# A change to a kernel

A Trainium2 kernel in raw Bass. Each change is traced through the code before it is run; then its result is given, and at the end why.

## The inputs

From the reference program:

~~~python
D_MODEL = 1024
BATCH = 1
SEQ = 512
DEPTH = 2
N_MIXERS = 2
N_A_LAYERS = (DEPTH + 1) // 2
N_B_LAYERS = DEPTH // 2
HG_EXPAND = 128
HG_HEADS = D_MODEL // HG_EXPAND
HG_KDIM = HG_EXPAND
HG_VDIM = D_MODEL // HG_HEADS
HG_CHUNK = 32
ATT_HEAD_DIM = 128
ATT_HEADS = D_MODEL // ATT_HEAD_DIM
DILATED_GROUPS = ((128, 1), (512, 4), (2048, 16))
N_GROUPS = len(DILATED_GROUPS)
ATT_QKV_COLS = N_GROUPS * 3 * ATT_HEADS * ATT_HEAD_DIM
ROPE_THETA = 500000.0
ROPE_DIM = ATT_HEAD_DIM // 4
D_FF = -(-(8 * D_MODEL) // (3 * 256)) * 256
NORM_EPS = 1e-6
ATT_HEADS_2 = 8
ATT_KV_HEADS = 2
ATT_HEAD_DIM_2 = 64
ATT_GROUP = ATT_HEADS_2 // ATT_KV_HEADS
WINDOW = 128
ATT_BLOCK = 128
ROPE_DIM_2 = ATT_HEAD_DIM_2 // 4
M_HEADS = 4
M_QK_DIM = 64
M_V_DIM = 128
M_CHUNK = 64
D_FF_2 = 4 * D_MODEL
EPS = 1e-6
ATT_Q_W = ATT_HEADS_2 * ATT_HEAD_DIM_2
ATT_KV_W = ATT_KV_HEADS * ATT_HEAD_DIM_2
M_QK_W = M_HEADS * M_QK_DIM
M_V_W = M_HEADS * M_V_DIM
D_IN = sum(IN_WIDTHS)
def setup_inputs(seed=0):
    out = dict(first_inputs(seed))
    for name, value in second_inputs(seed + 1).items():
        if name != "x":
            out[name + "_2"] = value
    return out
def setup_inputs(seed=0):
    import zlib
    import numpy as np
    out = dict(_drawn_inputs(seed))
    spreads = {}
    factors = {'norm_mix_2': 6.487,
     'att_q_norm_2': 8.0,
     'att_k_norm_2': 8.0,
     'att_sinks_2': 34.363,
     'm_head_norm_2': 8.0,
     'norm_ffn_2': 3.713}
    for name, (base, spread) in spreads.items():
        noise = np.random.default_rng([zlib.crc32(name.encode()), seed]).standard_normal(out[name].shape)
        drawn = base * np.exp(spread * noise) if base else spread * noise
        out[name] = jnp.asarray(drawn.astype(out[name].dtype))
    for name, factor in factors.items():
        out[name] = (out[name] * factor).astype(out[name].dtype)
    return out
~~~

## The kernel

This version passes the check below. Parts that the changes do not touch are left out, as marked.

~~~python
import concourse.bass as bass
import numpy as np
from concourse import mybir
from contextlib import ExitStack
F32 = mybir.dt.float32
F32R = mybir.dt.float32r
BF16 = mybir.dt.bfloat16
U16 = mybir.dt.uint16
I32 = mybir.dt.int32
ACT = mybir.ActivationFunctionType
ALU = mybir.AluOpType
AX = mybir.AxisListType.X
P = 128
S = 512
D = 1024
KT = D // P
TB = S // P
NEG = -1.0e30
EPS = 1e-6
HG_HEADS, HG_CHUNK = 8, 32
# ... lines 21 to 25 left out
SW_HEADS, SW_DIM = 8, 64
M_HEADS, M_CHUNK, M_DK = 4, 64, 64
FF2 = 4096
Z = {"q_a": 0, "k_a": 512, "v_a": 640, "q_m": 768, "k_m": 1024, "v_m": 1280, "o_m": 1792, "if": 2304, "gate": 2312}
ADA_BLOCKS = 12
ADA_FIRST = 4
SLOTS = 3
def constants():
# ... lines 34 to 39 left out
    mask32 = (s // HG_CHUNK == c // HG_CHUNK) & (s <= c)
# ... lines 41 to 50 left out
    first = {k: np.asarray(v, np.float32) for k, v in f.items()}
# ... lines 52 to 67 left out
    second = {k: np.asarray(v, np.float32) for k, v in g.items()}
# ... lines 69 to 96 left out
class Counts:
    def __init__(self, eng):
        self.eng, self.seen, self.given = eng, {}, {}
    def take(self, sem, n=1):
        self.seen[sem] = self.seen.get(sem, 0) + n
        self.eng.wait_ge(sem, self.seen[sem])
    def skip(self, sem, n):
        self.seen[sem] = self.seen.get(sem, 0) + n
    def at(self, sem):
        return self.seen.get(sem, 0)
    def give(self, ins, sem, n=1):
        ins.then_inc(sem, n)
        self.given[sem] = self.given.get(sem, 0) + n
    def made(self, sem, n):
        self.given[sem] = self.given.get(sem, 0) + n
    def own(self, sem):
        self.eng.wait_ge(sem, self.given[sem])
def gemm_plan():
    plan, order = {}, []
    def add(name, blocks, ktiles, evictor):
        chunks = -(-ktiles // 4)
        order.append(name)
        plan[name] = dict(blocks=blocks, chunks=chunks, ktiles=ktiles, evictor=evictor)
    def ffn1(l):
# ... lines 121 to 130 stand in the diff
    for p in range(4):
        add(f"at_qk{p}", 3, KT, "act")
    add("at_out", 2, KT, "dve")
    ffn1(1)
    for l in range(2):
# ... lines 136 to 146 left out
        g.update(c0=c, t0=t, inner0=inner, mine=freed[g["evictor"]], other=freed["dve" if g["evictor"] == "act" else "act"])
# ... lines 148 to 152 left out
def build(nc, a, out, where1, where2, where3, stop=None):
    plan, order, n_chunks = gemm_plan()
# ... lines 155 to 158 left out
    def sb(name, shape, dt=F32, stack=None):
        return (stack or ctx).enter_context(nc.sbuf_tensor(name, shape, dt))
    def sem(name):
        return ctx.enter_context(nc.semaphore(name))
    with ctx:
        hT = sb("hT", [P, KT, S])
        yT = sb("yT", [P, KT, S])
        u_hi, u_lo = sb("u_hi", [P, KT, S], F32R), sb("u_lo", [P, KT, S], F32R)
        w_hi = [sb(f"w_hi{i}", [P, 4, 512], F32R) for i in range(SLOTS)]
        with ExitStack() as room:
            raw = [sb(f"raw{i}", [P, 4, 512], F32, room) for i in range(SLOTS)]
        w_lo = [sb(f"w_lo{i}", [P, 4, 512], F32R) for i in range(SLOTS)]
        tmp = sb("tmp", [P, 8, S])
# ... lines 172 to 179 stand in the diff
            sel4, selk = sb("sel4", [P, 512], F32, room), sb("selk", [P, 2, P], F32, room)
        ada_raw = sb("ada_raw", [P, 2, 4, 512])
        ada_room = ExitStack()
        acc, mask32 = sb("acc", [P, 512], F32, ada_room), sb("mask32_sb", [P, P], F32, ada_room)
        with ExitStack() as room:
            hg_q, hg_f, hg_g = (sb(n, [P, 8, S], F32, room) for n in ("hg_q", "hg_f", "hg_g"))
            hg_v = sb("hg_v", [P, TB, D], F32, room)
            decay = sb("decay", [P, HG_HEADS, S // HG_CHUNK], F32, room)
# ... lines 188 to 210 left out
        hg_state = yT[:, 0:4, :].rearrange("p a (b c) -> p (a b) c", c=P)
# ... lines 212 to 220 left out
        G = ctx.enter_context(nc.psum_tensor("G", [P, 4, 512], F32))
        X = ctx.enter_context(nc.psum_tensor("X", [P, 4, 512], F32))
        s_raw = [sem(f"raw_landed{i}") for i in range(SLOTS)]
        s_hi, s_lo = sem("w_hi_ready"), sem("w_lo_ready")
        s_inner, s_tile = sem("inner_chunk_used"), sem("tile_summed")
        s_free = {"act": sem("act_freed_tile"), "dve": sem("dve_freed_tile")}
        s_in, s_con, s_con2 = sem("inputs_landed"), sem("masks_landed"), sem("rope_tables_landed")
        s_ada, s_ada_first = [sem("ada_landed0"), sem("ada_landed1")], sem("first_ada_landed1")
        s_astep, s_asum, s_mod = sem("ada_product_added"), sem("ada_summed"), sem("mod_ready")
        s_dve, s_act = sem("dve_order"), sem("act_order")
        s_sq, s_sqd, s_std = sem("square_ready"), sem("square_summed"), sem("std_ready")
        s_diag, s_spread = sem("rstd_on_diagonal"), sem("rstd_spread")
        s_yout, s_ysum, s_rstd = sem("half_y_copied"), sem("half_y_summed"), sem("rstd_ready")
        s_part, s_first, s_acc, s_mix = sem("half_tile_summed"), sem("first_square_ready"), sem("first_squares_added"), sem("mix_ready")
        s_h, s_n, s_uhi, s_u = sem("h_tile_ready"), sem("normed_tile_ready"), sem("u_hi_ready"), sem("u_ready")
        s_silu, s_ff, s_fhi, s_fr = sem("silu_ready"), sem("hidden_ready"), sem("hidden_hi_ready"), sem("hidden_split")
# ... lines 237 to 244 stand in the diff
        ws = {k: sem("window_" + k) for k in ("q_squares", "k_squares", "q_sums", "k_sums", "q_std", "k_std", "q_scaled", "q_rotated", "k_rotated", "k_spread", "k_ready",
                                              "scores", "maximum", "weights", "normalized", "transposed", "copied", "output", "done", "sinks")}
        s_gate = sem("gates_ready")
        at = {k: sem("attention_" + k) for k in ("rotated", "scores", "maximum", "weights", "transposed", "copied",
                                                 "output", "scaled", "output_transposed", "done")}
        s_rope1, s_res, s_out = sem("first_rope_done"), sem("result_ready"), sem("result_written")
# ... lines 251 to 260 left out
        LBC, HNG, MHN = 104, 112, 120
        NMIX, NFFN, QN, KN = 64, 80, 96, 98
        A1, C1, A2, C2 = 0, 8, 16, 24
        blk = lambda j: slice(j * P, (j + 1) * P)
# ... lines 265 to 287 left out
        def z_ended(T):
            if not 8 <= T - 1 < Z_TICKS:
                return None
            kind, b, s, m = z_tick(T - 1)
# ... lines 292 to 297 left out
            return 62 + 4 * h
        def heads_at(T, after):
            return [h for h in range(M_HEADS) if head_start(h) + after == T]
        def keys_of(i):
# ... lines 302 to 313 stand in the diff
        HEADS = set(TAILS.values())
        half = [slice(0, 256), slice(256, 512)]
        def half_tile(hf, m):
            return G[:, 2 * hf + m // 2, (m % 2) * 256:(m % 2) * 256 + 256]
# ... lines 318 to 344 left out
        def wait_used(eng, c):
            name, b, s = where_chunk[c]
            g = plan[name]
            if s < g["chunks"] - 1:
                eng.wait_ge(s_inner, g["inner0"] + b * (g["chunks"] - 1) + s + 1)
            else:
                eng.wait_ge(s_tile, g["t0"] + 4 * b + 4)
# ... lines 352 to 359 stand in the diff
                return one(a["attn_w_out"][0])
            if name == "at_v":
                return [(0, rows(a["attn_w_in"][0])[:, :, (b // 2) * 3 * D + 2 * D + (b % 2) * 512:][:, :, 0:512])]
            if name.startswith("at_qk"):
# ... lines 364 to 473 left out
        def _(act):
            n = Counts(act)
            sc = nc.scalar
            def split(name, b, s):
                g = plan[name]
                c = g["c0"] + b * g["chunks"] + s + 2
                if c >= n_chunks:
                    return
                slot = c % SLOTS
                act.wait_ge(s_raw[slot], landed(c))
                nk, w = extent(c)
                sc.copy(w_hi[slot][:, 0:nk, 0:w], raw[slot][:, 0:nk, 0:w]).then_inc(s_hi, 1)
            def linear(name, evict, after=None, bs=None):
                g = plan[name]
                for b in bs or blocks(name):
                    for s in range(g["chunks"] - 1):
                        split(name, b, s)
                    evict(g, b)
                    split(name, b, g["chunks"] - 1)
                    if after:
                        after(b)
            def evicted(g, b, m, *instructions):
                act.wait_ge(s_tile, b * 4 + (g["t0"] + m + 1))
                for f in instructions[:-1]:
                    f()
                instructions[-1]().then_inc(s_free["act"], 1)
# ... lines 500 to 517 left out
                    act.wait_ge(s_tile, g["t0"] + 4 + 2 * i + 2)
# ... lines 519 to 532 left out
                        act.wait_ge(s_tile, g["t0"] + m + 1)
# ... lines 534 to 670 left out
            def split_tiles(src, hi, s_done, ready=None):
                for k in range(KT):
                    if ready:
                        ready(k)
                    n.give(sc.copy(hi[:, k, :], src[:, k, :]), s_done)
# ... lines 676 to 678 left out
            for s in range(2):
                act.wait_ge(s_raw[s], 32)
                sc.copy(w_hi[s][:, :, :], raw[s][:, :, :]).then_inc(s_hi, 1)
            sc.sem_inc(s_free["act"], 4)
            def first_norm(l, q, ready, src):
                norm(ready, src)
                to_u(lambda k: mix[:, 32 * l + 16 * q + k:32 * l + 16 * q + k + 1],
# ... lines 686 to 712 stand in the diff
                    act.wait_ge(at["transposed"], t + 1)
                    nb, pt = w0 // P, att_pt[t % 2]
                    if i < TB - 1:
                        sc.copy(pt[:, 0:w0], X[:, 2, 0:w0])
                        ins = sc.copy(pt[0:32 * (i + 1), w0:w0 + 256], X[0:32 * (i + 1), 2, w0:w0 + 256])
# ... lines 718 to 720 left out
                for t in att_at(T, 1):
# ... lines 722 to 724 left out
                    sc.activation(att_p[t % 2][:, 0:w], X[:, t % 2, 0:w], ACT.Exp, bias=stat[:, c + 1:c + 2], scale=ATT_SCALE,
                                  accum_out=stat[:, c + 2:c + 3]).then_inc(at["weights"], 1)
                for t in att_at(T, 7):
                    if t % TB == TB - 1:
                        h = t // TB
                        act.wait_ge(at["output_transposed"], h + 1)
                        sc.copy(yT[:, h, :].rearrange("p (i a r) -> p i a r", i=TB, r=4), X[:, 3, :].rearrange("p (i r a) -> p i a r", i=TB, r=4)).then_inc(at["done"], 1)
# ... lines 732 to 748 left out
                    act.wait_ge(s_tile, plan["at_out"]["t0"])
# ... lines 750 to 771 left out
            def window(T, l):
# ... lines 773 to 776 left out
                for u in win_at(T, 1):
                    c = 12 * (u % 2)
                    n.take(ws["maximum"])
                    for a_ in range(2):
                        sc.activation(win_p[u % 2][:, 256 * a_:256 * a_ + 256], X[:, a_, 0:256], ACT.Exp,
                                      bias=stat[:, c + 2 + a_:c + 3 + a_], scale=SW_DIM ** -0.5, accum_out=stat[:, c + 4 + a_:c + 5 + a_])
# ... lines 783 to 829 left out
            def z_ticks(l):
                z_freed[0] = plan[f"z{l}"]["mine"] + 20
                for T in range(8, Z_TICKS):
# ... lines 833 to 838 left out
                        act.wait_ge(s_tile, plan[f"br{l}"]["t0"])
# ... lines 840 to 843 left out
                    if ended is not None and ended[0] != "br":
                        kind, b, m = ended
                        z_evict(l, kind, b, m)
                    kind, b, s, m = z_tick(T)
# ... lines 848 to 854 left out
            def z_evict(l, kind, b, m):
# ... lines 856 to 872 left out
                elif m < 2:
                    evicted(g, b, m, lambda: sc.copy(z_om[:, 2 + m, :], G[:, m, :]))
                else:
                    evicted(g, b, m, lambda: sc.activation(z_if[:, m - 2, :], G[0:4, m, :], ACT.Identity, bias=gbias[:, 2 * l + m - 2:2 * l + m - 1]))
# ... lines 877 to 897 stand in the diff
                    def gates(g, b):
                        for m in range(2):
                            act.wait_ge(s_tile, b * 4 + (g["t0"] + m + 1))
                            act.wait_ge(s_free["dve"], b * 4 + (g["mine"] - 1 + m))
                            sc.activation(fold(silu_g[:, m, :]), summed_tile(name, b, m), ACT.Silu).then_inc(s_silu, 1)
                        for m in range(2):
                            act.wait_ge(s_free["dve"], b * 4 + (g["mine"] + 3 + m))
                            sc.copy(hid_hi[:, b * 2 + m, :], hid_f[:, m, :]).then_inc(s_fhi, 1)
# ... lines 906 to 948 left out
        def _(dve):
            n = Counts(dve)
            v = nc.vector
            tt, ts, stt = v.tensor_tensor, v.tensor_scalar, v.scalar_tensor_tensor
            def link(ins):
                n.give(ins, s_dve)
                n.own(s_dve)
            def split(name, b, s):
                g = plan[name]
                c = g["c0"] + b * g["chunks"] + s + 2
                if c >= n_chunks:
                    return
                slot = c % SLOTS
                dve.wait_ge(s_hi, c + 1)
                nk, w = extent(c)
                tt(w_lo[slot][:, 0:nk, 0:w], raw[slot][:, 0:nk, 0:w], w_hi[slot][:, 0:nk, 0:w].bitcast(F32), ALU.subtract).then_inc(s_lo, 1)
            def linear(name, evict, after=None, bs=None):
                g = plan[name]
                for b in bs or blocks(name):
                    ada = ada_index(name, b)
                    for s in range(g["chunks"] - 1):
                        split(name, b, s)
                    if ada is not None:
                        ada_products(ada)
                    evict(g, b)
                    if ada is not None:
                        ada_add(ada)
                    split(name, b, g["chunks"] - 1)
                    if after is not None:
                        after(b)
            def evicted(g, b, m, f):
                dve.wait_ge(s_tile, b * 4 + (g["t0"] + m + 1))
# ... lines 981 to 988 stand in the diff
                        dve.wait_ge(s_ada_first, i * 16 + 16)
                    else:
                        dve.wait_ge(s_ada[1], i * 16 + (16 - 16 * ADA_FIRST))
                    for k in range(4):
                        c = cond[:, 4 * s + k:4 * s + k + 1]
                        if s == k == 0:
                            ins = ts(acc[:, :], ada_raw[:, 0, 0, :], c, None, ALU.mult)
                        else:
                            dve.wait_ge(s_astep, i * 8 + (4 * s + k))
                            ins = stt(acc[:, :], ada_raw[:, s, k, :], c, acc[:, :], ALU.mult, ALU.add)
                        ins.then_inc(s_astep, 1)
            def ada_add(i):
                dve.wait_ge(s_asum, i + 1)
                tt(mod[:, bass.ds(i * 4, 4)], X[:, 3, 0:4], cols_a[:, bass.ds(i * 4, 4)], ALU.add).then_inc(s_mod, 1)
# ... lines 1003 to 1017 left out
            def split_lo(src, hi, lo, s_done):
                for k in range(KT):
                    n.take(s_done)
                    n.give(tt(lo[:, k, :], src[:, k, :], hi[:, k, :].bitcast(F32), ALU.subtract), s_u)
            parts = [0]
            def boundary(name):
                g = plan[name]
                s0 = g["chunks"] - 2
                c0, summed = residual(name), name.startswith("ffn_out")
# ... lines 1027 to 1048 left out
                def reciprocal(hf):
                    n.take(s_std)
                    j = slice(2 * hf, 2 * hf + 2)
                    n.give(v.reciprocal(rstd[:, 1, j], rstd[:, 0, j]), s_rstd)
                def scaled(hf, i):
# ... lines 1054 to 1070 left out
                        dve.wait_ge(s_tile, g["t0"] + 4 + 2 * i + 2)
# ... lines 1072 to 1081 left out
                        dve.wait_ge(s_tile, g["t0"] + 4 + 2 * i + 2)
# ... lines 1083 to 1087 left out
                def normed(hf, k):
# ... lines 1089 to 1172 left out
            def mixing(l, q):
                m0, c0, g0 = 48 * l + 24 * q, 32 * l + 16 * q, 32 * l + 16 * q
                stt(mix[:, c0:c0 + 8], mod[:, m0 + 8:m0 + 16], 1.0, cols_b[:, g0:g0 + 8], ALU.add, ALU.mult)
                return stt(mix[:, c0 + 8:c0 + 16], mod[:, m0 + 16:m0 + 24], 1.0, cols_b[:, g0 + 8:g0 + 16], ALU.add, ALU.mult)
# ... lines 1177 to 1193 left out
            for s in range(2):
                dve.wait_ge(s_hi, s + 1)
                tt(w_lo[s][:, :, :], raw[s][:, :, :], w_hi[s][:, :, :].bitcast(F32), ALU.subtract).then_inc(s_lo, 1)
            ada_add(0)
            for i in range(1, ADA_FIRST):
                ada_products(i)
                if i == 1:
                    norm_tail()
                ada_add(i)
# ... lines 1203 to 1263 stand in the diff
                c_a = float(np.float32(6.28125))
                c_b = float((np.array([two_pi - c_a], np.float32).view(np.uint32) & np.uint32(0xFFFFF000)).view(np.float32)[0])
                c_c = float(np.float32(two_pi - c_a - c_b))
                magic = float(1.5 * 2 ** 23)
# ... lines 1268 to 1406 left out
            def k_end(h):
                pr = h // 2
                for j in range(TB):
                    ins = ts(tmp[:, 3, blk(j)], z_km[:, j, pr * P:(pr + 1) * P], mcol[:, 16 + 4 * j + h:17 + 4 * j + h], None, ALU.mult)
                n.give(ins, ms["k_end"])
# ... lines 1412 to 1458 left out
            def z_ticks(l):
                for T in range(8, Z_TICKS):
# ... lines 1461 to 1471 left out
                    kind, b, s, m = z_tick(T)
# ... lines 1473 to 1487 left out
            def copy_out(g, b):
                for m in range(4):
                    evicted(g, b, m, lambda: v.tensor_copy(yT[:, b * 4 + m, :], G[:, m, :]))
            def add_out(dst):
                def f(g, b):
                    for m in range(4):
# ... lines 1494 to 1506 stand in the diff
                        mixing(1, 0)
                        n.give(mixing(1, 1), s_mix)
                    elif name in ("at_out", "ffn_out11"):
                        v.sem_inc(s_mix, 1)
# ... lines 1511 to 1513 left out
                elif name.startswith("ffn_in"):
                    l, hf = int(name[-2]), int(name[-1])
                    fr, fhi, silu = n.at("fr"), n.at("fhi"), n.at("silu")
                    def product(g, b):
                        for m in range(2):
                            dve.wait_ge(s_silu, b * 2 + (silu + m + 1))
                            v.sem_inc(s_free["dve"], 1)
# ... lines 1521 to 1523 left out
                        for m in range(2):
                            dve.wait_ge(s_fhi, b * 2 + (fhi + m + 1))
                            dve.wait_ge(s_free["dve"], b * 4 + (g["mine"] + 3 + m))
                            tt(hid_lo[:, b * 2 + m, :], hid_f[:, m, :], hid_hi[:, b * 2 + m, :].bitcast(F32), ALU.subtract).then_inc(s_fr, 1)
# ... lines 1528 to 1580 left out
        def _(pe):
            n = Counts(pe)
            mm, tr = nc.tensor.matmul, nc.tensor.transpose
            def linear(name, x_hi, x_lo, tiles=None, x0=lambda b: 0, after=None, tick=None):
                g = plan[name]
                other = "dve" if g["evictor"] == "act" else "act"
                if name not in HEADS and name != "at_out":
                    pe.wait_ge(s_free[other], g["other"])
                for b in blocks(name):
                    if name in HEADS and b == 0:
                        head(name, x_hi, x_lo, tiles)
                    elif name in TAILS and b == 1:
                        tail(name, x_hi, x_lo)
                    else:
                        plain(name, b, x_hi, x_lo, tiles, x0, range(1 if name == "at_out" and b == 0 else 0, g["chunks"]), tick=tick)
                    ada = ada_index(name, b)
                    if ada is not None:
                        ada_sum(ada)
                    if after is not None:
                        after(b)
            OUT_TICKS = (100, 102, 104, 106)
            def plain(name, b, x_hi, x_lo, tiles, x0, chunks, ms=range(4), tick=None):
                g = plan[name]
                for s in chunks:
# ... lines 1605 to 1608 left out
                    for m in ms:
# ... lines 1610 to 1616 left out
                        for part in (spec if isinstance(spec, list) else [None]):
                            for k in range(nk):
# ... lines 1619 to 1622 left out
                                for iw, ix in PASSES:
                                    first = kk == 0 and (iw, ix) == (0, 0) and (part is None or part is spec[0])
# ... lines 1625 to 1717 left out
            def head(name, x_hi, x_lo, tiles):
                g = plan[name]
                other = "dve" if g["evictor"] == "act" else "act"
                kind = kind_before[name]
# ... lines 1722 to 1773 left out
            def ada_sum(i):
                pe.wait_ge(s_astep, i * 8 + 8)
                if not isinstance(i, int) or i > 0:
                    pe.wait_ge(s_mod, i)
                for q in range(4):
                    ins = mm(X[:, 3, q:q + 1], acc[:, blk(q)], ones[:, 0:1], start=True, stop=True, skip_group_check=True)
                ins.then_inc(s_asum, 1)
# ... lines 1781 to 1793 left out
            def transposes(out_bank, src, count, sem_, dst0=0):
                for j in range(count):
                    ins = tr(out_bank[:, blk(dst0 + j)], src(j), ident)
                if sem_ is not None:
                    n.give(ins, sem_)
                return ins
# ... lines 1800 to 1802 left out
            for k in range(KT):
                if k == 4:
                    n.take(s_h, 1)
                transposes((G if k < 4 else X)[:, k % 4, :], lambda j: x_view[:, j, blk(k)], TB, p2d)
            n.take(s_h, 7)
            ada_sum(0)
# ... lines 1809 to 1849 stand in the diff
                    pe.wait_ge(at["scaled"], t + 1)
                    if i == 0 and h:
                        pe.wait_ge(at["done"], h)
                    ins = tr(X[:, 3, blk(i)], att_o[t % 2], ident)
                    if i == TB - 1:
                        ins.then_inc(at["output_transposed"], 1)
                for t in att_at(T, 0):
# ... lines 1857 to 1861 left out
                    if t >= 2:
                        pe.wait_ge(at["scaled"], t - 1)
# ... lines 1864 to 2019 left out
            def u_ready():
                operand[name] = (s_u, n.at(s_u))
                n.skip(s_u, KT * (2 if name in HEADS else 1))
            n.skip(s_fr, 2)
            fr = [0]
            def token_tiles(b, m):
# ... lines 2026 to 2028 left out
            def z_tiles(b, m):
# ... lines 2030 to 2032 left out
                    return [(m, (0, 512), (0, 512))]
                if b == 3 and m < 2:
                    return [(2 * m + j, (0, 256), (256 * j, 256 * j + 256)) for j in range(2)]
                if b == 4 and m >= 2:
# ... lines 2037 to 2051 stand in the diff
                    if hf == 0:
                        u_ready()
                    linear(name, u_hi, u_lo)
                    operand[f"ffn_out{l}{hf}"] = (s_fr, n.at(s_fr))
                    n.skip(s_fr, FF1_TILES[hf])
# ... lines 2057 to 2098 left out
def make(nc, inputs, stop=None):
    first, second, m = constants()
# ... lines 2101 to 2104 left out
    arrays.update(in_con1=con1, in_con2=con2, in_masks=masks)
# ... lines 2106 to 2118 left out
~~~

## The check

Each version is built for the chip and then run in the instruction-level simulator with its race detector on. The run must end, and the outputs must be finite and agree with the reference within bounds. A version can fail by a data race, a semaphore race, a deadlock, NaN or inf, wrong values, a read of memory that it has not written, or a refusal by the build. The simulator fills memory that was never written with NaN and refuses most reads of bytes that still belong to an earlier tile.

## Change 1, to the kernel above

~~~diff
--- before.py
+++ after.py
@@ -121,10 +121,7 @@
         for half, n in enumerate(FF1_TILES):
             add(f"ffn_in{l}{half}", n // 2, KT, "dve")
             add(f"ffn_out{l}{half}", 2, n, "dve")
-    add("hg_q", 2, KT, "act")
-    add("hg_f", 2, KT, "act")
-    add("hg_v", 2, KT, "act")
-    add("hg_g", 2, KT, "act")
+    add("hg", 8, KT, "act")
     add("hg_out", 2, KT, "dve")
     ffn1(0)
     add("at_v", 6, KT, "act")
@@ -172,8 +169,9 @@
         con1 = sb("con1", [P, max(v[1] for v in where1.values())])
         cols_a, cols_b = sb("cols_a", [P, P]), sb("cols_b", [P, P])
         mod, mix, cond, lbc = sb("mod", [P, 96]), sb("mix", [P, 64]), sb("cond", [P, KT]), sb("lbc", [P, 3, KT])
-        sinks, gbias, stat = sb("sinks", [P, 16]), sb("gbias", [4, 4]), sb("stat", [P, 24])
-        rstd = sb("rstd", [P, 3, TB])
+        sinks, stat = sb("sinks", [P, 16]), sb("stat", [P, 24])
+        last_columns = sb("rstd_and_gate_bias", [P, 16])
+        rstd, gbias = last_columns[:, 0:3 * TB].rearrange("p (a j) -> p a j", a=3), last_columns[0:M_HEADS, 12:16]
         with ExitStack() as room:
             masks = sb("masks", [P, max(v[1] for v in where3.values())], U16, room)
             cosT, sinT = sb("cosT", [P, S], F32, room), sb("sinT", [P, S], F32, room)
@@ -237,8 +235,8 @@
         d2p, d2a = sem("dve_made_for_pe"), sem("dve_made_for_act")
         a2d, a2p = sem("act_made_for_dve"), sem("act_made_for_pe")
         p2d, p2a = sem("pe_made_for_dve"), sem("pe_made_for_act")
-        hs = {k: sem("hgrn_" + k) for k in ("scores", "masked", "k_end", "k_end_transposed", "k_end_copied", "updates",
-                                            "states", "output", "squares", "std", "normed", "transposed", "done")}
+        hs = {k: sem("hgrn_" + k) for k in ("logs", "sums", "decays", "ready", "scores", "masked", "k_end", "k_end_transposed", "k_end_copied", "updates",
+                                            "states", "output", "squares", "std", "normed", "transposed", "scaled", "done")}
         ms = {k: sem("mlstm_" + k) for k in ("softplus", "rows", "rows_exp", "columns", "columns_copied", "k_transposed", "k_copied", "exponents", "weights_exp",
                                              "q_alone", "k_end", "scores", "decay", "weights", "q_decayed", "updates", "states",
                                              "output", "squares", "variance", "std", "normed", "transposed", "done")}
@@ -302,12 +300,22 @@
             return (i - 1, i) if i else (0,)
         def m_bank(c):
             return (2, c // 2) if c % 2 else (c // 6, c // 2 % 3)
-        def decay_heads(name, b):
-            first = {"hg_f": -2, "hg_v": 2, "hg_g": 6}[name] + 2 * b
-            return range(first, first + 2) if 0 <= first < HG_HEADS else ()
+        HG, HG_TICKS = (("q", 0), ("f", 0), ("v", 0), ("f", 1), ("q", 1), ("v", 1), ("g", 0), ("g", 1)), 64
+        HG_LOGS, HG_SCANS, HG_EXPS, HG_READY = ((17, 18), (33, 35)), (19, 20, 36, 37), (20, 21, 37, 38), (21, 22, 41, 42)
+        HG_ADA = {ADA_FIRST: (1, 2, 4), ADA_FIRST + 1: (5, 6, 8), ADA_FIRST + 2: (9, 10, 12), ADA_FIRST + 3: (13, 14, 16),
+                  ADA_FIRST + 4: (17, 18, 20), ADA_FIRST + 5: (26, 27, 28), ADA_FIRST + 6: (31, 32, 33), ADA_FIRST + 7: (44, 45, 46)}
+        def hg_start(h):
+            return 24 + 5 * h if h < 4 else 31 + 4 * h
+        def hg_back(h):
+            return hg_start(h) + (7 if 4 <= h < 7 else 5)
+        def hg_at(T, after):
+            return [h for h in range(HG_HEADS) if hg_start(h) + after == T]
+        def hg_pair(ticks, T):
+            return range(2 * ticks.index(T), 2 * ticks.index(T) + 2) if T in ticks else ()
+        def hg_landed(kind, h):
+            return plan["hg"]["mine"] + 4 * HG.index((kind, h // 4)) + h % 4 + 1
         def ada_index(name, b):
-            first = {"hg_q": ADA_FIRST, "hg_f": ADA_FIRST + 2, "hg_v": ADA_FIRST + 4, "hg_g": ADA_FIRST + 6,
-                     "ffn_in00": ADA_FIRST + 7, "ffn_out00": ADA_FIRST + 13, "ffn_in01": ADA_FIRST + 15}
+            first = {"ffn_in00": ADA_FIRST + 7, "ffn_out00": ADA_FIRST + 13, "ffn_in01": ADA_FIRST + 15}
             return first[name] + b if name in first and (name, b) != ("ffn_in00", 0) else None
         TAILS = {"hg_out": "ffn_in00", "ffn_out01": "at_v", "at_out": "ffn_in10", "ffn_out11": "z0",
                  "mo0": "ff_in00", "ff_out01": "z1", "mo1": "ff_in10"}
@@ -352,8 +360,9 @@
         def source(name, s, b, k0, k1):
             rows = lambda w: w.rearrange("(t p) n -> p t n", p=P)[:, k0:k1, :]
             one = lambda w, n=512, off=0: [(0, rows(w)[:, :, bass.ds(b * 512 + off, n)])]
-            if name in ("hg_q", "hg_f", "hg_v", "hg_g"):
-                return one(a["hgrn_w_in"][0], off=D * ("hg_q", "hg_f", "hg_v", "hg_g").index(name))
+            if name == "hg":
+                kind, hf = HG[b]
+                return [(0, rows(a["hgrn_w_in"][0])[:, :, bass.ds(D * "qfvg".index(kind) + 512 * hf, 512)])]
             if name == "hg_out":
                 return one(a["hgrn_w_out"][0])
             if name == "at_out":
@@ -686,27 +695,61 @@
                      lambda k: mod[:, 48 * l + 24 * q + k:48 * l + 24 * q + k + 1])
             def h_ready(k):
                 n.take(s_h)
-            def hgrn_sigmoids(name, b):
-                for h in decay_heads(name, b):
-                    if h == 0:
-                        act.wait_ge(s_free["act"], plan["hg_f"]["mine"] + 8)
-                    else:
-                        n.take(d2a)
-                    sc.activation(tmp[:, 0, :], hg_f[:, h, :], ACT.Sigmoid)
-                    n.give(sc.activation(tmp[:, 1, :], hg_f[:, h, :], ACT.Sigmoid, scale=-1.0), a2d)
-            def hgrn():
-                for h in range(-1, HG_HEADS + 1):
-                    if h + 1 < HG_HEADS:
-                        n.take(hs["k_end_transposed"])
-                        n.give(sc.copy(tmp[:, 1, :], G[:, 1, :]), hs["k_end_copied"])
-                    if 0 <= h < HG_HEADS:
-                        n.take(hs["output"])
-                        for j in range(TB):
-                            ins = sc.activation(tmp[:, 4, blk(j)], G[:, 2, blk(j)], ACT.Square, accum_out=stat[:, j:j + 1])
-                        n.give(ins, hs["squares"])
-                        n.own(hs["squares"])
-                        n.give(sc.activation(rstd[:, 0, :], stat[:, 0:TB], ACT.Sqrt, bias=EPS, scale=1.0 / P), hs["std"])
-                n.take(hs["done"], HG_HEADS)
+            def hgrn(T):
+                Dc, Di = (lambda h: hg_g[:, h % 4, :]), (lambda h: hg_g[:, 4 + h % 4, :])
+                for hf in range(2):
+                    four = slice(4 * hf, 4 * hf + 4)
+                    if T == HG_LOGS[hf][0]:
+                        if hf:
+                            n.take(hs["ready"], 4)
+                        act.wait_ge(s_free["act"], hg_landed("f", 4 * hf + 3))
+                        n.give(sc.activation(yT[:, 4:8, :], hg_f[:, four, :], ACT.Sigmoid, scale=-1.0), s_act)
+                        n.own(s_act)
+                        n.give(sc.activation(hg_f[:, four, :], hg_f[:, four, :], ACT.Sigmoid), s_act)
+                    elif T == HG_LOGS[hf][1]:
+                        n.own(s_act)
+                        for h in range(4 * hf, 4 * hf + 4):
+                            n.give(sc.activation(hg_f[:, h, :], hg_f[:, h, :], ACT.Ln, scale=lbc[:, 1, h:h + 1], bias=lbc[:, 0, h:h + 1]), hs["logs"])
+                for h in hg_pair(HG_EXPS, T):
+                    n.take(hs["sums"])
+                    sc.activation(Dc(h), hg_f[:, h, :], ACT.Exp)
+                    n.give(sc.activation(Di(h), hg_f[:, h, :], ACT.Exp, scale=-1.0), hs["decays"])
+                for h in [h for h in range(HG_HEADS) if hg_back(h) == T]:
+                    n.take(hs["transposed"])
+                    n.give(sc.activation(hg_q[:, h, :], X[:, 1, :], ACT.Identity, scale=cols_a[:, HNG + h:HNG + h + 1]), hs["scaled"])
+                for h in hg_at(T, 0):
+                    n.take(hs["k_end_transposed"])
+                    n.give(sc.copy(tmp[:, 1, :], X[:, 3, :]), hs["k_end_copied"])
+                for h in hg_at(T, 3):
+                    n.take(hs["output"])
+                    for j in range(TB):
+                        ins = sc.activation(tmp[:, 4, blk(j)], X[:, 0, blk(j)], ACT.Square, accum_out=stat[:, j:j + 1])
+                    n.give(ins, hs["squares"])
+                    n.own(hs["squares"])
+                    n.give(sc.activation(rstd[:, 0, :], stat[:, 0:TB], ACT.Sqrt, bias=EPS, scale=1.0 / P), hs["std"])
+            def hg_evict(b, m):
+                kind, hf = HG[b]
+                if kind == "q":
+                    evicted(plan["hg"], b, m, lambda: sc.activation(hg_q[:, 4 * hf + m, :], G[:, m, :], ACT.Silu))
+                elif kind == "f":
+                    evicted(plan["hg"], b, m, lambda: sc.copy(hg_f[:, 4 * hf + m, :], G[:, m, :]))
+                elif kind == "v":
+                    evicted(plan["hg"], b, m, lambda: sc.copy(hg_v[:, m, 512 * hf:512 * hf + 512], G[:, m, :]))
+                else:
+                    if (hf, m) == (0, 0):
+                        n.take(hs["ready"], 4)
+                    evicted(plan["hg"], b, m, lambda: sc.activation(hg_g[:, 4 * hf + m, :], G[:, m, :], ACT.Silu))
+            def hg_ticks():
+                for T in range(HG_TICKS + 1):
+                    if T and (T - 1) % 8 // 4 == 1:
+                        hg_evict((T - 1) // 8, (T - 1) % 4)
+                    hgrn(T)
+                    if T < HG_TICKS and T % 4 == 2:
+                        split("hg", T // 8, T % 8 // 4)
+                act.wait_ge(s_tile, plan["hg_out"]["t0"])
+                for k in range(KT):
+                    n.take(hs["done"])
+                    n.give(sc.copy(u_hi[:, k, :], hg_g[:, k, :]), s_uhi)
             def attention(T):
                 for t in att_at(T, 2):
                     i, w0 = t % TB, att_width(t % TB)[0]
@@ -877,21 +920,8 @@
             first_norm(0, 0, h_ready, hT)
             for name in order:
                 l = int(name[-2]) if name.startswith(("ffn", "ff_")) else 0
-                if name == "hg_q":
-                    linear(name, lambda g, b: [evicted(g, b, m, lambda: sc.activation(hg_q[:, b * 4 + m, :], G[:, m, :], ACT.Silu)) for m in range(4)])
-                elif name == "hg_f":
-                    linear(name, lambda g, b: [evicted(g, b, m, lambda: sc.copy(hg_f[:, b * 4 + m, :], G[:, m, :])) for m in range(4)],
-                           after=lambda b: hgrn_sigmoids("hg_f", b))
-                elif name == "hg_v":
-                    linear(name, lambda g, b: [evicted(g, b, m, lambda: sc.copy(hg_v[:, m, bass.ds(b * 512, 512)], G[:, m, :])) for m in range(4)],
-                           after=lambda b: hgrn_sigmoids("hg_v", b))
-                elif name == "hg_g":
-                    linear(name, lambda g, b: [evicted(g, b, m, lambda: sc.activation(hg_g[:, b * 4 + m, :], G[:, m, :], ACT.Silu)) for m in range(4)],
-                           after=lambda b: hgrn_sigmoids("hg_g", b))
-                    n.made(s_free["act"], plan["hg_g"]["mine"] + 8)
-                    n.own(s_free["act"])
-                    hgrn()
-                    split_tiles(hg_g, u_hi, s_uhi)
+                if name == "hg":
+                    hg_ticks()
                 elif name in TAILS:
                     norm_tail(name)
                 elif name.startswith("ffn_in"):
@@ -981,8 +1011,8 @@
                 f().then_inc(s_free["dve"], 1)
             def nothing(g, b):
                 pass
-            def ada_products(i):
-                for s in range(2):
+            def ada_products(i, parts=range(2)):
+                for s in parts:
                     if s == 0:
                         dve.wait_ge(s_ada[0], i * 16 + 16)
                     elif isinstance(i, int) and i < ADA_FIRST:
@@ -1203,61 +1233,79 @@
             dve.wait_ge(s_mod, ADA_FIRST)
             link(stt(mix[:, 0:8], mod[:, 8:16], 1.0, cols_b[:, 0:8], ALU.add, ALU.mult))
             to_u(hT)
-            def hgrn_decays(name, b):
-                F, K, F1, Dc, Di = (tmp[:, i, :] for i in (2, 1, 3, 4, 5))
-                for h in decay_heads(name, b):
-                    if h == 0:
-                        link(v.memset(F1, 0.0))
-                    n.take(a2d)
-                    ts(F, tmp[:, 0, :], lbc[:, 1, h:h + 1], lbc[:, 0, h:h + 1], ALU.mult, ALU.add)
-                    link(ts(K, K, lbc[:, 1, h:h + 1], None, ALU.mult))
-                    link(v.tensor_copy(F1[:, ::HG_CHUNK], F[:, ::HG_CHUNK]))
-                    link(v.memset(F[:, ::HG_CHUNK], 0.0))
-                    link(v.tensor_tensor_scan(Dc, F, F1, 0.0, ALU.mult, ALU.add))
-                    v.reciprocal(Di, Dc)
-                    v.tensor_copy(decay[:, h, :], Dc[:, HG_CHUNK - 1::HG_CHUNK])
-                    link(tt(hg_q[:, h, :], hg_q[:, h, :], Dc, ALU.mult))
-                    link(tt(hg_f[:, h, :], K, Di, ALU.mult))
-                    if h < HG_HEADS - 1:
-                        v.sem_inc(d2a, 1)
-                        n.made(d2a, 1)
-            def hgrn():
-                dve.wait_ge(s_free["act"], plan["hg_g"]["mine"] + 8)
+            def hgrn(T):
                 chunks = lambda t: t.rearrange("p (n c) -> p n c", c=HG_CHUNK)
                 by4 = lambda t: t.rearrange("p (j c) -> p j c", j=TB)
-                def k_end(h):
+                if T == HG_LOGS[0][0]:
+                    link(v.memset(tmp[:, 6, :], 1.0))
+                    link(v.memset(tmp[:, 6, ::HG_CHUNK], 0.0))
+                for h in hg_pair(HG_SCANS, T):
+                    n.take(hs["logs"])
+                    n.give(v.tensor_tensor_scan(hg_f[:, h, :], tmp[:, 6, :], hg_f[:, h, :], 0.0, ALU.mult, ALU.add), hs["sums"])
+                for h in hg_pair(HG_READY, T):
+                    Dc, Di = hg_g[:, h % 4, :], hg_g[:, 4 + h % 4, :]
+                    n.take(hs["decays"])
+                    dve.wait_ge(s_free["act"], hg_landed("q", h))
+                    v.tensor_copy(decay[:, h, :], Dc[:, HG_CHUNK - 1::HG_CHUNK])
+                    tt(hg_q[:, h, :], hg_q[:, h, :], Dc, ALU.mult)
+                    n.give(stt(hg_f[:, h, :], yT[:, 4 + h % 4, :], lbc[:, 1, h:h + 1], Di, ALU.mult, ALU.mult), hs["ready"])
+                for h in hg_at(T, 0):
+                    n.take(hs["scores"])
+                    n.give(tt(by4(tmp[:, 2 + h % 2, :]), by4(X[:, 2, :]), mask32[:, :].unsqueeze(1).broadcast_to([P, TB, P]), ALU.mult), hs["masked"])
+                for h in hg_at(T, 1):
+                    n.take(hs["updates"])
+                    link(v.tensor_copy(hg_state[:, 1, :], X[:, 0, 0:P]))
+                    for c in range(1, 15):
+                        ins = stt(hg_state[:, c + 1, :], hg_state[:, c, :], decay[:, h, c:c + 1], X[:, c % 4, blk(c // 4)], ALU.mult, ALU.add)
+                        if c < 14:
+                            link(ins)
+                    n.give(ins, hs["states"])
+                for i, (first, second, summed) in HG_ADA.items():
+                    if T in (first, second):
+                        ada_products(i, (0,) if T == first else (1,))
+                for h in hg_at(T, 4):
+                    n.take(hs["std"])
+                    link(v.reciprocal(rstd[:, 1, :], rstd[:, 0, :]))
+                    if h:
+                        n.take(hs["transposed"])
+                    n.give(tt(by4(tmp[:, 5, :]), by4(X[:, 0, :]), rstd[:, 1, :].unsqueeze(2).broadcast_to([P, TB, P]), ALU.mult), hs["normed"])
+                for h in hg_at(T, -1):
                     if h:
                         n.take(hs["k_end_transposed"])
-                    n.give(tt(chunks(tmp[:, 0, :]), chunks(hg_f[:, h, :]),
-                              decay[:, h, :].unsqueeze(2).broadcast_to([P, 16, HG_CHUNK]), ALU.mult), hs["k_end"])
-                k_end(0)
-                for h in range(-1, HG_HEADS + 1):
-                    if 0 <= h < HG_HEADS:
-                        n.take(hs["updates"])
-                        link(v.tensor_copy(hg_state[:, 1, :], X[:, 0, 0:P]))
-                        for c in range(1, 15):
-                            ins = stt(hg_state[:, c + 1, :], hg_state[:, c, :], decay[:, h, c:c + 1],
-                                      X[:, c % 4, blk(c // 4)], ALU.mult, ALU.add)
-                            if c < 14:
-                                link(ins)
-                        n.give(ins, hs["states"])
-                    if h + 1 < HG_HEADS:
-                        n.take(hs["scores"])
-                        n.give(tt(by4(tmp[:, 2 + (h + 1) % 2, :]), by4(G[:, 0, :]),
-                                  mask32[:, :].unsqueeze(1).broadcast_to([P, TB, P]), ALU.mult), hs["masked"])
-                    if h + 2 < HG_HEADS:
-                        k_end(h + 2)
-                    if h >= 1:
-                        n.take(hs["transposed"])
-                        n.give(stt(hg_g[:, h - 1, :], G[:, 3, :], cols_a[:, HNG + h - 1:HNG + h], hg_g[:, h - 1, :],
-                                   ALU.mult, ALU.mult), hs["done"])
-                    if 0 <= h < HG_HEADS:
-                        n.take(hs["std"])
-                        link(v.reciprocal(rstd[:, 1, :], rstd[:, 0, :]))
-                        n.give(tt(by4(tmp[:, 5, :]), by4(G[:, 2, :]), rstd[:, 1, :].unsqueeze(2).broadcast_to([P, TB, P]), ALU.mult),
-                               hs["normed"])
+                    n.own(hs["ready"])
+                    n.give(tt(chunks(tmp[:, 0, :]), chunks(hg_f[:, h, :]), decay[:, h, :].unsqueeze(2).broadcast_to([P, 16, HG_CHUNK]), ALU.mult),
+                           hs["k_end"])
+                for i, (first, second, summed) in HG_ADA.items():
+                    if T == summed:
+                        ada_add(i)
+            def hg_gated(h):
+                n.take(hs["scaled"])
+                dve.wait_ge(s_free["act"], hg_landed("g", h))
+                n.give(tt(hg_g[:, h, :], hg_q[:, h, :], hg_g[:, h, :], ALU.mult), hs["done"])
+            def hg_lower(k):
+                n.take(s_uhi)
+                n.give(tt(u_lo[:, k, :], hg_g[:, k, :], u_hi[:, k, :].bitcast(F32), ALU.subtract), s_u)
+            def hg_ticks():
+                for T in range(HG_TICKS):
+                    hgrn(T)
+                    if T == 47:
+                        dve.wait_ge(s_mod, ADA_BLOCKS)
+                        mixing(0, 0)
+                        n.give(mixing(0, 1), s_mix)
+                    elif T == 57:
+                        for h in range(4):
+                            hg_gated(h)
+                    if T % 4 == 3:
+                        split("hg", T // 8, T % 8 // 4)
+                for h in range(4, 7):
+                    hg_gated(h)
                 n.own(hs["done"])
-                split_lo(hg_g, u_hi, u_lo, s_uhi)
+                for k in range(4):
+                    hg_lower(k)
+                hg_gated(7)
+                n.own(hs["done"])
+                for k in range(4, KT):
+                    hg_lower(k)
             def rope_tables():
                 n.take(s_con, 64)
                 two_pi = 2 * np.pi
@@ -1494,13 +1542,8 @@
                         evicted(g, b, m, lambda: tt(dst[:, b * 4 + m, :], dst[:, b * 4 + m, :], G[:, m, :], ALU.add))
                 return f
             for name in order:
-                if name in ("hg_q", "hg_f", "hg_v", "hg_g"):
-                    linear(name, nothing, after=None if name == "hg_q" else lambda b: hgrn_decays(name, b))
-                    if name == "hg_g":
-                        dve.wait_ge(s_mod, ADA_BLOCKS)
-                        mixing(0, 0)
-                        n.give(mixing(0, 1), s_mix)
-                        hgrn()
+                if name == "hg":
+                    hg_ticks()
                 elif name in TAILS:
                     if name == "ffn_out01":
                         dve.wait_ge(s_mod, 24)
@@ -1809,41 +1852,47 @@
             norm()
             for i in range(1, ADA_FIRST):
                 ada_sum(i)
-            def hgrn():
-                pe.wait_ge(s_free["act"], plan["hg_g"]["mine"] + 8)
-                for h in range(-1, HG_HEADS + 1):
-                    if 0 <= h < HG_HEADS:
-                        n.take(hs["k_end_copied"])
-                        for c in range(15):
-                            r = slice(32 * (c % 4), 32 * (c % 4) + 32)
-                            ins = mm(X[:, c % 4, blk(c // 4)], tmp[r, 1, blk(c // 4)], hg_v[r, c // 4, blk(h)],
-                                     start=True, stop=True, skip_group_check=True)
-                        n.give(ins, hs["updates"])
-                    if h >= 1:
-                        n.take(hs["normed"])
-                        if h >= 2:
-                            n.take(hs["done"])
-                        transposes(G[:, 3, :], lambda j: tmp[:, 5, blk(j)], TB, hs["transposed"])
-                    if h + 1 < HG_HEADS:
-                        if h >= 0:
-                            n.take(hs["masked"])
-                        for j in range(TB):
-                            ins = mm(G[:, 0, blk(j)], hg_f[:, h + 1, blk(j)], hg_q[:, h + 1, blk(j)], start=True, stop=True, skip_group_check=True)
-                        n.give(ins, hs["scores"])
-                        n.take(hs["k_end"])
-                        transposes(G[:, 1, :], lambda j: tmp[:, 0, blk(j)], TB, hs["k_end_transposed"])
-                    if 0 <= h < HG_HEADS:
-                        n.take(hs["states"])
-                        if h == HG_HEADS - 1:
-                            n.take(hs["masked"])
-                        for j in range(TB):
-                            mm(G[:, 2, blk(j)], tmp[:, 2 + h % 2, blk(j)], hg_v[:, j, blk(h)], start=j == 0, stop=False, skip_group_check=True)
-                        for c in range(1, 16):
-                            r = slice(32 * (c % 4), 32 * (c % 4) + 32)
-                            ins = mm(G[r, 2, blk(c // 4)], hg_q[:, h, 32 * c:32 * c + 32], hg_state[:, c, :],
-                                     start=False, stop=c == 15, skip_group_check=True, tile_position=(0, 32 * (c % 4)))
-                        n.give(ins, hs["output"])
-                n.take(hs["done"])
+            def hgrn(T):
+                for h in hg_at(T, 0):
+                    n.take(hs["ready"])
+                    for j in range(TB):
+                        ins = mm(X[:, 2, blk(j)], hg_f[:, h, blk(j)], hg_q[:, h, blk(j)], start=True, stop=True, skip_group_check=True)
+                    n.give(ins, hs["scores"])
+                    n.take(hs["k_end"])
+                    pe.wait_ge(s_mod, max(i for i, t in HG_ADA.items() if t[2] < T) + 1)
+                    transposes(X[:, 3, :], lambda j: tmp[:, 0, blk(j)], TB, hs["k_end_transposed"])
+                for h in hg_at(T, 1):
+                    n.take(hs["k_end_copied"])
+                    n.take(hs["masked"])
+                    if h:
+                        pe.wait_ge(hs["normed"], h)
+                    back = sum(hg_back(e) < T for e in range(HG_HEADS))
+                    if back:
+                        pe.wait_ge(hs["scaled"], back)
+                    if h % 4 == 0:
+                        pe.wait_ge(s_free["act"], hg_landed("v", h + 3))
+                    for c in range(15):
+                        r = slice(32 * (c % 4), 32 * (c % 4) + 32)
+                        ins = mm(X[:, c % 4, blk(c // 4)], tmp[r, 1, blk(c // 4)], hg_v[r, c // 4, blk(h)],
+                                 start=True, stop=True, skip_group_check=True)
+                    n.give(ins, hs["updates"])
+                for h in hg_at(T, 3):
+                    n.take(hs["states"])
+                    for j in range(TB):
+                        mm(X[:, 0, blk(j)], tmp[:, 2 + h % 2, blk(j)], hg_v[:, j, blk(h)], start=j == 0, stop=False, skip_group_check=True)
+                    for c in range(1, 16):
+                        r = slice(32 * (c % 4), 32 * (c % 4) + 32)
+                        ins = mm(X[r, 0, blk(c // 4)], hg_q[:, h, 32 * c:32 * c + 32], hg_state[:, c, :],
+                                 start=False, stop=c == 15, skip_group_check=True, tile_position=(0, 32 * (c % 4)))
+                    n.give(ins, hs["output"])
+                for h in [h for h in range(HG_HEADS) if hg_back(h) == T]:
+                    n.take(hs["normed"])
+                    transposes(X[:, 1, :], lambda j: tmp[:, 5, blk(j)], TB, hs["transposed"])
+                for i, (first, second, summed) in HG_ADA.items():
+                    if T == summed:
+                        ada_sum(i)
+            def hg_tiles(b, m):
+                return [(m, (0, 512), (0, 512))] if HG[b][0] == "v" else None
             def attention(T):
                 for t in att_at(T, 6):
                     h, i = divmod(t, TB)
@@ -2037,15 +2086,13 @@
                     return (256 + 4 * (m - 2), 260 + 4 * (m - 2))
                 return None
             for name in order:
-                if name in ("hg_q", "hg_f", "hg_v", "hg_g"):
-                    if name == "hg_q":
-                        u_ready()
-                    linear(name, u_hi, u_lo, token_tiles if name == "hg_v" else None)
-                    if name == "hg_g":
-                        hgrn()
-                elif name in ("hg_out", "at_out"):
-                    if name == "hg_out":
-                        u_ready()
+                if name == "hg":
+                    u_ready()
+                    linear(name, u_hi, u_lo, hg_tiles, tick=hgrn)
+                elif name == "hg_out":
+                    u_ready()
+                    linear(name, u_hi, u_lo, tick=lambda t: hgrn(HG_TICKS + t))
+                elif name == "at_out":
                     linear(name, u_hi, u_lo)
                 elif name.startswith("ffn_in"):
                     l, hf = int(name[-2]), int(name[-1])
~~~

### Trace

1. The diff in order.
   - Plan: `hg_q/f/v/g` become one `hg` of 8 blocks.
   - `gbias` and `rstd` become views of one [P,16] tensor.
   - `hs` gains `logs, sums, decays, ready, scaled`.
   - New tick tables replace `decay_heads`; `ada_index` loses its hg entries.
   - `source` takes columns by `HG[b]`.
   - ACT: `hgrn(T)`, `hg_evict`, `hg_ticks`.
   - DVE: `ada_products` in parts, `hgrn(T)`, `hg_gated`, `hg_lower`.
   - PE: `hgrn(T)` works in X banks 0 to 3, and one tick runs inside `hg_out`.

2. Views. `last_columns[:, 0:12]` gives 3×4 for `rstd`, and columns 12..15 of partitions 0..3 give `gbias`. The bytes are disjoint and both start at partition 0. Growth is negligible, and five more semaphores add little to the list.

3. Columns and order. `HG` is q0 f0 v0 f1 q1 v1 g0 g1. The offset `D * "qfvg".index(kind) + 512 * hf` equals the old `off + b*512`. Evictions fall at T=8b+5..8b+8: q0 5..8, f0 13..16, v0 21..24, f1 29..32, q1 37..40, v1 45..48, g0 53..56, g1 61..64. `hg_landed("v",3)` is mine+12, the count after block 2. Splits at T%4==2 (ACT) and 3 (DVE) pass (b,s) through (7,1), as `linear` did.

4. Decay algebra. ACT puts sigmoid(-f) in `yT[:,4:8]`, then sigmoid(f) in place, then `Ln` with scale `lbc[:,1]` and bias `lbc[:,0]`: the log of the old F. The scan with `tmp[:,6]` (ones, zero at each chunk head) sums logs and restarts each 32 columns. Exp gives Dc and exp(-sum) gives Di, formerly `reciprocal`. `ready` multiplies sigmoid(-f)·lbc1·Di, the old K·Di. Value ranges match the old product and reciprocal.

5. Is half 1 written over half 0? At T=33 ACT does `n.take(hs["ready"], 4)` before rewriting `yT[:,4:8]`; Dc and Di slots `h % 4` are rewritten only at T=37 and 38, behind the same wait. g0's first eviction takes four more `ready`, given at T=41 and 42, before overwriting `hg_g`. `hg_state` is `yT[:,0:4]`, separate from rows 4..7.

6. Head ticks: starts 24,29,34,39,47,51,55,59; backs 29,34,39,44,54,58,62,64. For h=0: `k_end` T=23, after `ready` at T=21 with `n.own(hs["ready"])`; scores in X2 and transposes in X3 at T=24; updates in all four banks at T=25 after `k_end_copied`, `masked` and the v count; output in X0 at T=27 after `states`; `normed` at 28; transposed into X1 at 29; `scaled` at 29.

7. X0 reuse: updates of h=1 at T=30 wait `normed` ≥ 1. DVE's `normed` follows `std`, hence ACT's squares, so both readers of X0 are finished. X2 and X3 at T=29 follow `n.take(hs["states"])` of h=0 at T=27. The next write of `rstd[:,0]` follows that head's output, which follows this `normed` wait.

8. X1 reuse: `back` counts backs below T. At T=30 it is 1; at T=48, 4; at T=52 still 4, since back(4)=54. At T=54 PE first takes `states` of h=5 in its output step, so DVE has finished X1, then transposes h=4. At T=56 it is 5, at T=60, 6.

9. Can T=64 overwrite X1 while ACT still reads head 6? No updates stand between backs 62 and 64, and PE has no direct `scaled` ≥ 7 wait. At T=62 ACT issues head 6's `scaled` activation first, then head 7's squares and `std`. The Trainium skill's PSUM page calls ScalarE's queue strict FIFO, and `n.own(hs["squares"])` stands before the Sqrt. Head 7's `normed` takes `std`, and PE takes that `normed` before the transpose. The chain std → normed → transpose orders the read.

10. Ada in X3. Sums fall at 4,8,12,16,20,28,33,46. At T=28 head 0's states were taken at 27; at 33 head 1's at 32; at 46 head 3's at 42. Before the X3 transposes PE waits `s_mod` for max index + 1: T=24 → 9, T=29 → 10, T=34 → 11, T=47 → 12. Those equal the adds finished. `acc` is rewritten at 5,9,13,17,26,31,44, each after the previous `ada_add`, which waits `s_asum`. Indices 4..11 are all covered, and `ffn_in00` resumes at 12.

11. SBUF scratch. `tmp[:,0]` is rewritten after `k_end_transposed`; `tmp[:,1]` after the next head's transposes, which PE issues behind the updates; `tmp[:,2+h%2]` has a two-head cycle; `tmp[:,5]` waits `transposed`. `hg_state` is rewritten after the next `updates`, issued behind the previous output matmuls. `hg_q[:,h]` receives the scaled output only after `transposed`, which lies past PE's last read of it.

12. Cross waits in one tick. T=54: PE output of h=5 needs DVE T=52; the back of h=4 needs DVE T=51; ACT takes `transposed` then `output`, both issued without needing ACT at 54. T=59: DVE masks head 7, then takes head 6's `std` (58) and head 5's `transposed` (58). T=48: PE waits v1's last eviction, which needs tile 47 only. No wait points to a later tick.

13. The tail. DVE finishes T=63, gates heads 4..6, then lowers k=0..3. ACT at T=64 evicts g1's last tile, takes `transposed` 8 and gives `scaled` 8, then copies `u_hi` as `done` arrives. DVE gates 7 after `scaled` 8. PE's head-7 transpose is tick 0 of `hg_out`. Does that tick precede the wait on `u`? Lines 1610 to 1616 and 1619 to 1622 are left out; a tick behind the operand wait would hang. ACT's numbering, evicting tile T-1 before `hgrn(T)`, fits a tick before its tile. Old `u` reads are finished by `act.wait_ge(s_tile, plan["hg_out"]["t0"])`.

14. The ada loader is also unprinted; if it used `ada_index`, blocks 4..11 would never arrive. Its semaphore counts depend only on i in the printed consumers, so nothing printed shows this fault.

15. Operands: ScalarE and VectorE read PSUM, PE reads SBUF, and each VectorE instruction has at most one PSUM input. The old `d2a`/`a2d` pairs vanish on both sides together, so counts stay balanced.

16. No printed line yields a fault. The riskiest access is the T=64 transpose into X1, closed by the `std` to `normed` chain; the remaining doubt is where the unprinted tick and loader sit. The forecast is that the version passes, with a hang as the runner-up.

Verdict before the run: it passes the check (chance of passing: 77 in 100).

### Result

The version passed the check. It also gave the right result on a Trainium2 chip.

## Why change 1 passed

A near version failed with a data race:

~~~text
PsumBankConflict: PSUM bank conflict (core 0): PE WRITE(X) and the earlier DVE READ(X) both use PSUM bank 4, partitions 0-31, and nothing orders them: the earlier instruction is DVE instruction #291 and engine PE is only synchronized with DVE instructions through #289.
Prior Instruction I-4257 : DVE TensorTensor wait:S[hgrn_transposed]>=4 out=[dt.float32@tmp_set+2560:[[4096, 128], [1, 512]]] in=[dt.float32@X_set:[[2048, 128], [1, 512]], dt.float32@rstd_and_gate_bias_set+4:[[16, 128], [1, 4], [0, 128]]] op=AluOpType.mult  update:S[hgrn_normed]++1
[cut]
~~~

From that version to this one:

~~~diff
--- before.py
+++ after.py
@@ -742,7 +742,7 @@
             def hg_ticks():
                 for T in range(HG_TICKS + 1):
-                    hgrn(T)
                     if T and (T - 1) % 8 // 4 == 1:
                         hg_evict((T - 1) // 8, (T - 1) % 4)
+                    hgrn(T)
                     if T < HG_TICKS and T % 4 == 2:
                         split("hg", T // 8, T % 8 // 4)
@@ -1865,4 +1865,6 @@
                     n.take(hs["k_end_copied"])
                     n.take(hs["masked"])
+                    if h:
+                        pe.wait_ge(hs["normed"], h)
                     back = sum(hg_back(e) < T for e in range(HG_HEADS))
                     if back:
~~~

The easiest place to break is PSUM bank X0, written by one head's updates while VectorE may still read the head before.

Up to head 4 an earlier take covers this: head 1's updates stand at T=30, and PE took head 0's `normed` at its back, T=29. Later backs are delayed. Head 4 starts at 47, gives `normed` at T=51, and is taken back at 54. Head 5's updates stand at T=52, so at T=52 PE has taken only four `normed`.

The take of `masked` does not help. At T=51 VectorE issues head 5's mask before head 4's reciprocal and normalising product. Without a further wait, updates may overlap that product's read.

`pe.wait_ge(hs["normed"], h)` closes it: head h-1's product has finished. Heads 6 and 7 need it alike.

The near version lacks this line. Its message names a DVE read of X waiting `S[hgrn_transposed]>=4`, the product of head 4. The PE write is likely head 5's update in X0, the bank numbered 4 after G's four. PE synchronised through #289, two before #291, fits mask, reciprocal, product. The rule that accesses by two engines to one bank and quadrant must be ordered comes from the message, and the Trainium skill's PSUM page agrees.

The trace in hindsight. Step 7 decided it, naming the `normed` wait that guards X0. It tried only "updates of h=1 at T=30", where PE's back at T=29 had already taken that `normed`. Heads 5, 6 and 7 (T=52, 56, 60), the ones that need the line, were not tried. Step 16 called the T=64 transpose into X1 the riskiest access; the near run shows X0.



Steps 13 and 14 rested on left-out lines. The pass settles that the tick in `hg_out` does not hang behind its operand wait, and that blocks 4 to 11 of the ada weights arrive.

To carry over. When a software pipeline delays one stage for some items only, recheck for those items every bank reuse that was ordered by that stage's semaphore take, not only for the first item.
